# A change to a kernel

A Trainium2 kernel in raw Bass. Each change is traced through the code before it is run; then its result is given, and at the end why.

## The inputs

From the reference program:

~~~python
D_MODEL = 1024
BATCH = 1
SEQ = 256
DEPTH = 2
D_FF = 2816
EPS = 1e-6
Q_BLOCK = 128
NEG_INF = -1e30
MLA_HEADS = 8
MLA_NOPE_DIM = 64
MLA_ROPE_DIM = 32
MLA_V_DIM = 64
MLA_Q_RANK = 256
MLA_KV_RANK = 128
ROPE_BASE = 10000.0
DIFF_HEADS = 8
DIFF_HEAD_DIM = 32
POOL_WINDOWS = (2, 4, 8, 16)
POOL_GROUP = 128
POOL_WIDTH = POOL_GROUP * len(POOL_WINDOWS)
N_BRANCH = 3
BRANCH_WIDTH = 512
DIFF_QK = DIFF_HEADS * 2 * DIFF_HEAD_DIM
DIFF_V = DIFF_HEADS * 2 * DIFF_HEAD_DIM
GATE_WIDTH = N_BRANCH * D_MODEL
IN_SPLITS = (MLA_Q_RANK, MLA_KV_RANK, MLA_ROPE_DIM, DIFF_QK, DIFF_QK, DIFF_V, POOL_WIDTH, GATE_WIDTH)
IN_WIDTH = sum(IN_SPLITS)
SB_HEADS = 8
SB_HEAD_DIM = D_MODEL // SB_HEADS
SB_WIDTH = SB_HEADS * SB_HEAD_DIM
SB_BLOCK = 128
S5_WIDTH = D_MODEL // 2
S5_GROUP = 16
S5_GROUPS = S5_WIDTH // S5_GROUP
S5_STATE = 64
S5_DT_MIN = 1e-3
S5_DT_MAX = 1e-1
EVEN_IN = 4 * SB_WIDTH + 2 * S5_WIDTH
EVEN_MIX = SB_WIDTH + S5_WIDTH
GLA_HEADS = 4
GLA_KEY = D_MODEL // 2
def setup_inputs(seed=0):
    out = dict(first_inputs(seed))
    for name, value in second_inputs(seed + 1).items():
        if name != "x":
            out[name + "_2"] = value
    return out
def setup_inputs(seed=0):
    import zlib
    import numpy as np
    out = dict(_drawn_inputs(seed))
    spreads = {}
    factors = {'ffn1_norm': 3.031,
     'mla_q_norm': 8.0,
     'mla_kv_norm': 8.0,
     'pool_b': 5.53,
     'sb_q_norm_g_2': 8.0,
     'sb_k_norm_g_2': 8.0,
     's5_lambda_re_2': 64.0,
     's5_lambda_im_2': 32.856,
     's5_log_dt_2': 35.016,
     's5_b_re_2': 45.296,
     's5_b_im_2': 46.92,
     's5_c_re_2': 46.624,
     's5_c_im_2': 46.128,
     's5_b_glu_2': 25.773,
     'gla_o_norm_g_2': 17.35}
    for name, (base, spread) in spreads.items():
        noise = np.random.default_rng([zlib.crc32(name.encode()), seed]).standard_normal(out[name].shape)
        drawn = base * np.exp(spread * noise) if base else spread * noise
        out[name] = __import__('jax').numpy.asarray(drawn.astype(out[name].dtype))
    for name, factor in factors.items():
        out[name] = (out[name] * factor).astype(out[name].dtype)
    return out
~~~

## The kernel

This version passes the check below. Parts that the changes do not touch are left out, as marked.

~~~python
from contextlib import ExitStack
from itertools import accumulate
import numpy as np
import concourse.bass as bass
from concourse import mybir
ALU = mybir.AluOpType
ACT = mybir.ActivationFunctionType
AX = mybir.AxisListType
F32 = mybir.dt.float32
F32R = mybir.dt.float32r
I32 = mybir.dt.int32
P = 128
SEQ = 256
D = 1024
# ... lines 15 to 22 left out
SLOT_PARTS = (PIECES, 4, 2)
# ... lines 24 to 37 left out
T_TRI, T_CAUSAL, T_STRICT, T_CHUNK = 0, 128, 512, 640
T_SEG, T_CNT, T_INVF, T_SIGN = 768, 1024, 1088, 1089
T_TIME, T_IDENT, T_WIDTH = 1090, 1346, 1474
# ... lines 41 to 44 left out
S_CQ, S_CKV, S_DQ, S_UQ, S_UKV, S_DK, S_DV, S_POOL, S_GATE = 0, 1, 2, 4, 5, 6, 8, 10, 12
# ... lines 46 to 48 left out
QUAD = 32
KV_RANK = 128
# ... lines 51 to 87 left out
    def __init__(self, sem, base=0):
        self.sem, self.base = sem, base
    def __call__(self, count):
        return self.sem, self.base + count
class Core:
    def __init__(self, nc, ctx, weights):
# ... lines 94 to 97 left out
        sb = lambda name, shape, dt=F32: ctx.enter_context(nc.sbuf_tensor(name, shape, dt))
        self.raw = sb("w_raw", [P, RING, SLOT])
        self.vec = sb("vectors", [P, V_WIDTH])
        self.tab = sb("table", [P, T_WIDTH])
        self.constants = sb("constants", [P, 2])
        self.eps, self.quarter = self.constants[:, 0:1], self.constants[:, 1:2]
        self.wh = sb("w_high", [P, RING, SLOT + ROOM], F32R)
        self.wl = sb("w_low", [P, RING, SLOT + ROOM], F32R)
        self.rstd = sb("rstd", [P, SEQ + 2])
        self.h = sb("resid", [P, DT, SEQ])
        self.x = sb("x", [P, 2, DT, SEQ], F32R)
        self.xh, self.xl = self.x[:, 0], self.x[:, 1]
        self.sq = sb("scratch", [P, DT, SEQ])
        self.rt = sb("rms", [P, SEQ])
        self.dist = sb("distance", [P, 3 * P])
        self.cos, self.sin = sb("cos", [P, SEQ]), sb("sin", [P, SEQ])
        self.ones = sb("ones", [P, 5, P])
        self.ps = ctx.enter_context(nc.psum_tensor("ps", [P, 8, 512], F32))
        self.landed = [self.sem(f"landed{j}") for j in range(RING)]
        self.hi_made, self.lo_made, self.done = self.sem("hi_made"), self.sem("lo_made"), self.sem("bank_filled")
        self.resid_done, self.sq_made, self.sum_made, self.mean_made, self.root_made, self.rstd_made = (
            self.sem(s) for s in ("resid_done", "sq_made", "sum_made", "mean_made", "root_made", "rstd_made"))
        self.xh_made, self.xl_made, self.column_made = self.sem("xh_made"), self.sem("xl_made"), self.sem("column_made")
# ... lines 121 to 124 left out
    def sem(self, name):
        s = self.ctx.enter_context(self.nc.semaphore(name))
        self.sems.append(s)
        return s
    def bank(self, b, width=512):
        return self.ps[:, b, 0:width]
    def halves(self, b):
        return self.ps[:, b, :].rearrange("p (a t) -> p a t", a=2)
# ... lines 133 to 142 left out
    def dve_link(self, ins):
        self.links["dve"] += 1
        ins.then_inc(self.dve_chain, 1)
        self.nc.vector.wait_ge(self.dve_chain, self.links["dve"])
    def pool_link(self, ins):
        self.links["pool"] += 1
        ins.then_inc(self.pool_chain, 1)
        self.nc.gpsimd.wait_ge(self.pool_chain, self.links["pool"])
    def act_link(self, ins):
# ... lines 152 to 157 stand in the diff
        return self.rstd[:, SEQ + t:SEQ + t + 1]
    def made(self, n):
        return sum(SLOT_PARTS[:n + 1]) + max(n + 1 - len(SLOT_PARTS), 0)
# ... lines 161 to 165 left out
    def split_high(self, act, n):
# ... lines 167 to 173 left out
        act.activation(self.slot(self.wh, n)[:, f], self.slot(self.raw, n)[:, f], ACT.Copy).then_inc(self.hi_made, 1)
    def split_low(self, dve, n):
# ... lines 176 to 178 left out
        if n not in self.narrow:
            dve.tensor_tensor(self.slot(self.wl, n), self.slot(self.raw, n),
                              self.slot(self.wh, n).bitcast(F32), ALU.subtract).then_inc(self.lo_made, 1)
            return
        gained, gain, f = self.narrow[n]
        if f:
            dve.tensor_tensor(self.slot(self.wl, n)[:, 0:f], self.slot(self.raw, n)[:, 0:f],
                              self.slot(self.wh, n)[:, 0:f].bitcast(F32), ALU.subtract)
        dve.tensor_tensor(gained, self.slot(self.raw, n)[:, f:].rearrange("p (k n) -> p k n", k=DT),
                          gain.unsqueeze(2).to_broadcast([P, DT, QUAD]), ALU.mult).then_inc(self.lo_made, 1)
# ... lines 189 to 194 left out
        return (self.slot(w, n)[:, 0:kt * width].rearrange("p (k n) -> p k n", k=kt) for w in (self.wh, self.wl))
def exact3(pe, out, ah, al, bh, bl, start, stop):
# ... lines 197 to 202 stand in the diff
            k = 4 * half + q
            mm = pe.matmul(out[QUAD * q:QUAD * q + QUAD, :], w[:, k, :], x[:, k, :], start=(half == 0), stop=(half == 1),
                           skip_group_check=True)
    return mm
def first_parts(c, pe, n, k):
    parts = SLOT_PARTS[n]
    if n == 0:
        pe.wait_ge(c.xl_made, k + 1)
    if k % (DT // parts) == 0:
        pe.wait_ge(c.lo_made, sum(SLOT_PARTS[:n]) + k * parts // DT + 1)
def project(c, pe, bank, n, kt, norm=None, tokens=False, width=FC, x=None, midway={}):
# ... lines 214 to 238 left out
    for i, bank in enumerate(banks):
# ... lines 240 to 250 left out
B_SUM = 3
class Norm:
    def __init__(self, c, i, gain, fed, tokens=None, bank=B_SUM):
        self.c, self.gain, self.fed, self.spare, self.bank = c, gain, fed, c.rt, bank
# ... lines 255 to 259 left out
    def high(self, act, b):
# ... lines 261 to 265 left out
    def square(self, act, b):
        c = self.c
        act.activation(c.sq[:, 2 * b:2 * b + 2, :], c.h[:, 2 * b:2 * b + 2, :], ACT.Square).then_inc(c.sq_made, 1)
    def low(self, dve, b):
        c = self.c
        dve.wait_ge(*self.x_high(b + 1))
        for k in (2 * b, 2 * b + 1):
            ins = dve.scalar_tensor_tensor(out=c.xl[:, k, :], in0=c.h[:, k, :], scalar=self.gain[:, k:k + 1],
                                           in1=c.xh[:, k, :].bitcast(F32), op0=ALU.mult, op1=ALU.subtract)
        ins.then_inc(c.xl_made, 1)
    def square_more(self, act):
        pass
    def add_more(self, dve):
        pass
    def add_up(self, dve, sq):
        c = self.c
# ... lines 282 to 293 stand in the diff
    def root(self, act):
        c = self.c
        act.wait_ge(*self.averaged(1))
        act.activation(c.rt[:, :], c.bank(self.bank, SEQ), ACT.Sqrt, bias=c.eps[:, 0:1]).then_inc(c.root_made, 1)
    def reciprocal(self, dve):
        c = self.c
        dve.wait_ge(*self.rooted(1))
        dve.reciprocal(c.rstd[:, 0:SEQ], c.rt[:, :]).then_inc(c.rstd_made, 1)
        dve.wait_ge(*self.scaled(1))
    def columns(self, dve):
        c = self.c
        for t in range(2):
            f = slice(t * P, (t + 1) * P)
            ins = dve.tensor_tensor_reduce(self.spare[:, f], c.rstd[:, f], c.tab[:, T_IDENT:T_IDENT + P], 1.0, 0.0, ALU.mult,
                                           ALU.add, c.rstd[:, SEQ + t:SEQ + t + 1])
        ins.then_inc(c.column_made, 1)
class FirstNorm(Norm):
    LEFT = (0, 1, 4, 5)
    def square(self, act, b):
        c = self.c
        act.activation(c.sq[:, 2 * b:2 * b + 2, :], self.rows[:, 2 * b:2 * b + 2, :], ACT.Square).then_inc(c.sq_made, 1)
    def add(self, dve):
        sq = self.c.sq
        dve.wait_ge(*self.squared(4))
        dve.tensor_tensor(sq[:, 0:2, :], sq[:, 0:2, :], sq[:, 2:4, :], ALU.add)
        dve.tensor_tensor(sq[:, 4:6, :], sq[:, 4:6, :], sq[:, 6:8, :], ALU.add).then_inc(self.c.sum_made, 1)
    def average(self, pe, bank, sq):
        for k in self.LEFT:
            mm = pe.matmul(self.c.bank(bank, SEQ), self.c.ones[:, 0, :], sq[:, k, :], start=(k == 0), stop=(k == self.LEFT[-1]))
        return mm
class FinalNorm(Norm):
    def __init__(self, c, i, e, fed, tokens):
        super().__init__(c, i, e.gain, fed, tokens)
        self.e = e
    def square_more(self, act):
        c, e = self.c, self.e
        for k in range(DT):
            ins = act.activation(e.sq[:, k, :], c.h[:, k, :], ACT.Square, scale=e.vec[:, E_NORM + k:E_NORM + k + 1])
        ins.then_inc(e.sq_made, 1)
    def add_more(self, dve):
        dve.wait_ge(self.e.sq_made, 1)
        self.add_up(dve, self.e.sq).then_inc(self.e.sum_made, 1)
    def mean(self, pe):
        pe.wait_ge(self.e.sum_made, 1)
        self.average(pe, B_SUM + 1, self.e.sq).then_inc(self.c.mean_made, 1)
        pe.wait_ge(*self.summed(1))
        self.average(pe, B_SUM, self.c.sq).then_inc(self.e.first_mean, 1)
    def root(self, act):
        c, e = self.c, self.e
        act.wait_ge(*self.averaged(1))
        act.activation(e.mix[:, :], c.bank(B_SUM + 1, SEQ), ACT.Sqrt, bias=e.turn[:, 4:5]).then_inc(c.root_made, 1)
        act.wait_ge(e.first_mean, 1)
        act.activation(c.rt[:, :], c.bank(B_SUM, SEQ), ACT.Sqrt, bias=c.eps[:, 0:1]).then_inc(e.rooted, 1)
    def reciprocal(self, dve):
        c = self.c
        dve.wait_ge(*self.rooted(1))
        dve.reciprocal(c.rstd[:, 0:SEQ], self.e.mix[:, :]).then_inc(c.rstd_made, 1)
        dve.wait_ge(*self.scaled(1))
    def columns(self, dve):
# ... lines 353 to 360 left out
        dve.reciprocal(c.rstd[:, SEQ:SEQ + 2], e.turn[:, 0:2]).then_inc(c.column_made, 1)
    def first(self, dve):
        e = self.e
        dve.wait_ge(e.rooted, 1)
        dve.reciprocal(e.first[:, :], self.c.rt[:, :]).then_inc(e.first_made, 1)
# ... lines 366 to 377 left out
class Ffn:
    def __init__(self, c, b, i, base, units, norm, following, before, aside):
        self.c, self.b, self.base, self.units = c, b, base, units
        self.norm, self.next, self.before, self.aside = norm, following, before, aside
# ... lines 382 to 385 left out
    def scalar(self, act):
# ... lines 387 to 390 left out
        def high(s):
            act.wait_ge(*self.hid_made(s + 1))
            act.activation(b.hh[:, s % 2], b.up[:, :, :], ACT.Copy).then_inc(b.hid_high, 1)
# ... lines 394 to 420 left out
    def vector(self, dve):
# ... lines 422 to 438 left out
        def low(s):
# ... lines 440 to 515 left out
class FfnApart(Ffn):
# ... lines 517 to 586 left out
    def tensor(self, pe):
# ... lines 588 to 590 left out
        for s in range(FF_STEPS):
# ... lines 592 to 594 left out
            project(c, pe, B_GATE + s % 2, base + 2 * s, DT, norm=None if s else self.norm,
                    midway={DT // 2: mean} if s == 1 and base == 0 else {}).then_inc(c.done, 1)
# ... lines 597 to 622 left out
        sb = lambda n, shape, dt=F32: ctx.enter_context(c.nc.sbuf_tensor(f"ffn_{n}", shape, dt))
# ... lines 624 to 645 left out
def reduce_angle(dve, ln, ang, turns):
    ln(dve.tensor_scalar(turns, ang, 1.0 / TWO_PI, ROUND, ALU.mult, ALU.add))
    ln(dve.tensor_scalar(turns, turns, ROUND, None, ALU.subtract))
    for part in PI_PARTS:
        ln(dve.scalar_tensor_tensor(out=ang, in0=turns, scalar=-part, in1=ang, op0=ALU.mult, op1=ALU.add))
    ln(dve.tensor_scalar(ang, ang, PI_LOW, -PI_LOW, ALU.min, ALU.max))
class Setup(Nothing):
    def __init__(self, c, ctx, x, first, table, pos, vectors):
        self.c, self.x, self.first, self.table, self.pos, self.vectors, self.norm = c, x, first, table, pos, vectors, None
        sb = lambda n, shape, dt=F32: ctx.enter_context(c.nc.sbuf_tensor(f"setup_{n}", shape, dt))
        self.pos_i, self.pos_f = sb("pos_i", [P, SEQ], I32), sb("pos_f", [P, SEQ])
        self.posq_i, self.posq_f = sb("posq_i", [P, 2], I32), sb("posq_f", [P, 2])
        self.ang, self.turns, self.dist_n = sb("ang", [P, SEQ]), sb("turns", [P, SEQ]), sb("neg_dist", [P, 3 * P])
        self.room = sb("first", [P, DT, 2, SEQ])
        self.rows, self.weights = self.room[:, :, 0, :], self.room[:, :, 1, :]
        self.piece_in = [c.sem(f"piece_in{b}") for b in range(PIECES)]
        self.half_in, self.tables_in, self.angle_made, self.sines_made, self.ones_made = (
            c.sem(s) for s in ("half_in", "tables_in", "angle_made", "sines_made", "ones_made"))
    def arrived(self, b):
        return self.piece_in[b], 16 if b else 32
    def part(self, t, n, b):
        size = SLOT // SLOT_PARTS[n]
        return self.c.slot(t, n)[:, b * size:(b + 1) * size]
    def high_part(self, act, n, b):
        c = self.c
        raw = self.part(c.raw, n, b) if n else self.weights[:, b, :]
        act.activation(self.part(c.wh, n, b), raw, ACT.Copy).then_inc(c.hi_made, 1)
    def low_part(self, dve, n, b):
# ... lines 674 to 676 left out
        dve.tensor_tensor(self.part(c.wl, n, b), raw, self.part(c.wh, n, b).bitcast(F32), ALU.subtract).then_inc(c.lo_made, 1)
    def high(self, act, b):
        c = self.c
        act.wait_ge(*self.arrived(b))
        act.activation(c.xh[:, b, :], self.rows[:, b, :], ACT.Copy, scale=self.norm.gain[:, b:b + 1]).then_inc(c.xh_made, 1)
    def low(self, dve, b):
        c = self.c
        dve.wait_ge(c.xh_made, b + 1)
        dve.scalar_tensor_tensor(out=c.xl[:, b, :], in0=self.rows[:, b, :], scalar=self.norm.gain[:, b:b + 1],
                                 in1=c.xh[:, b, :].bitcast(F32), op0=ALU.mult, op1=ALU.subtract).then_inc(c.xl_made, 1)
    def sync(self, sp):
# ... lines 688 to 690 left out
        for b, s in enumerate((self.half_in, c.landed[1])):
# ... lines 692 to 696 left out
        sp.dma_start(self.pos_i[:, :], self.pos.to_broadcast([P, SEQ])).then_inc(self.tables_in, 16)
        with c.nc.allow_non_contiguous_dma(reason="256 positions, one a partition"):
            sp.dma_start(self.posq_i[:, :], self.pos.rearrange("o (a p) -> p (o a)", p=P)).then_inc(self.tables_in, 16)
        sp.dma_start(c.tab[:, :], self.table).then_inc(self.tables_in, 16)
        sp.dma_start(c.h[:, :, :], self.x).then_inc(c.resid_in, 16)
# ... lines 702 to 708 stand in the diff
        c = self.c
        act.dma_start(c.vec[:, 0:DT], self.vectors[:, 0:DT]).then_inc(self.piece_in[0], 16)
        act.preload_act_table(ACT.Sqrt)
        act.wait_ge(self.ones_made, 1)
        for b in range(PIECES):
            self.high(act, b)
            self.high_part(act, 0, b)
        for b in range(SLOT_PARTS[1]):
            if b % 2 == 0:
                act.wait_ge((self.half_in, c.landed[1])[b // 2], 16)
# ... lines 719 to 724 left out
    def tensor_first(self, pe):
        c = self.c
        pe.wait_ge(self.ones_made, 1)
        for _ in range(WARM):
            pe.matmul(c.bank(B_DOWN, P), c.ones[:, 0, :], c.ones[:, 1, :], start=True, stop=True)
    def first_vector(self, dve):
        c = self.c
        for b in range(PIECES):
            self.low(dve, b)
            self.low_part(dve, 0, b)
# ... lines 735 to 739 left out
    def vector(self, dve, s):
        c, ln, ang, turns = self.c, self.c.dve_link, self.ang[:, :], self.turns[:, :]
        if s == 3:
            dve.wait_ge(c.vec_in, 16)
            dve.wait_ge(self.tables_in, 48)
# ... lines 745 to 747 left out
        if s == 4:
            reduce_angle(dve, ln, ang, turns)
            dve.tensor_scalar(turns, ang, 0.5, None, ALU.mult).then_inc(self.angle_made, 1)
# ... lines 751 to 757 left out
        if s == 6:
            dve.wait_ge(self.sines_made, 2)
# ... lines 760 to 762 left out
    def scalar(self, act, s):
# ... lines 764 to 766 left out
        if s == 5:
            act.wait_ge(self.angle_made, 1)
            act.activation(c.sin[:, :], self.ang[:, :], ACT.Sin).then_inc(self.sines_made, 1)
            act.activation(c.cos[:, :], self.turns[:, :], ACT.Sin).then_inc(self.sines_made, 1)
BRANCH_ORDER = (0, 2, 1)
GATE_ORDER = (2, 0, 1)
B_S, B_POOL, B_T, B_O, B_SUMS, B_SPREAD = 2, 4, 6, 7, 3, 4
# ... lines 774 to 778 left out
def unit_of(n, part=0):
# ... lines 780 to 793 left out
    return next((v for v in range(u - 1, -1, -1) if unit_bank(v) == unit_bank(u)), None)
def emptied(u):
# ... lines 796 to 802 stand in the diff
    merged_low=4)
class MixerBuffers:
    def __init__(self, c, ctx):
        sb = lambda n, shape, dt=F32: ctx.enter_context(c.nc.sbuf_tensor(f"mix_{n}", shape, dt))
        self.arena = sb("arena", [P, 10, SEQ])
        self.kr = sb("k_rope", [P, SEQ])
        self.q, self.k, self.v = sb("q", [P, HEADS, SEQ]), sb("k", [P, HEADS, SEQ]), sb("v", [P, 2, HEADS * VD])
        self.dq, self.dk, self.dv = sb("dq", [P, 4, SEQ]), sb("dk", [P, 4, SEQ]), sb("dv", [P, 2, BR])
        self.pp = sb("pool_in", [P, 4, PAD + SEQ])
        self.sc, self.pr = sb("scores", [P, 2, 3 * P]), sb("probs", [P, 2, 3 * P])
        self.bias = sb("bias", [P, 2, 3 * P])
        self.pt = sb("probs_t", [P, 2, 3 * P])
        self.mx, self.nm, self.rs, self.rr = (sb(n, [P, 4]) for n in ("max", "neg_max", "row_sum", "inv_sum"))
# ... lines 816 to 821 left out
class Mixer:
    def __init__(self, c, m, l, base, units, norm, following):
        self.c, self.m, self.base, self.units, self.norm, self.next = c, m, base, units, norm, following
        self.resid = following.fed
        self.t = {n: Tally(m.sems[n], l * MIX_SEMS[n]) for n in MIX_SEMS}
        self.fold = m.pt[:, 1, 0:P]
# ... lines 828 to 833 stand in the diff
        return self.m.bias[:, 1, 0:P]
    def diff_root(self):
        return self.m.arena[:, 0, :]
    def gate(self, b, i):
        return (self.m.q, self.m.k, self.c.sq)[b][:, 2 * i:2 * i + 2, :]
# ... lines 839 to 842 left out
    def gpsimd(self, pool):
# ... lines 844 to 847 left out
        pool.wait_ge(*t["krope_step"](4))
# ... lines 849 to 855 left out
        pool.wait_ge(*t["q_roped"](1))
# ... lines 857 to 860 left out
        for i, (new, old) in enumerate(((pa, m.pp), (pb, pa), (pa, pb), (pb, pa))):
# ... lines 862 to 868 left out
    def scalar(self, act):
        c, m, t, base = self.c, self.m, self.t, self.base
        V = c.vec
        cq, ckv, nrm = m.arena[:, 0:2], m.arena[:, 2:3], m.arena[:, 3:6]
# ... lines 873 to 905 left out
        def copy_turned(a):
# ... lines 907 to 909 left out
            act.activation(m.pt[:, a % 2, :], c.bank(B_T, 3 * P), ACT.Copy).then_inc(t["turned_copied"].sem, 1)
# ... lines 911 to 913 left out
        def out_high(p):
            act.wait_ge(*t["pv_done"](2 * p + 2))
            act.activation(m.yh[:, p, :], c.bank(B_O, SEQ), ACT.Copy).then_inc(t["o_high"].sem, 1)
        after(S_CQ)
        self.norm.root(act)
        after(S_CKV)
# ... lines 920 to 927 stand in the diff
        act.activation(cqh[:, :, :], nrm[:, 0:2, :], ACT.Copy).then_inc(t["latent_hi"].sem, 1)
        act.activation(kvh[:, 0, :], nrm[:, 2, :], ACT.Copy).then_inc(t["latent_hi"].sem, 1)
        act.wait_ge(*t["krope_step"](3))
        act.activation(m.kr[:, :], c.bank(B_O, SEQ), ACT.Copy).then_inc(t["krope_step"].sem, 1)
        after(S_DQ + 1)
# ... lines 933 to 960 left out
        act.activation(m.ph[:, :, :], m.pp[:, :, PAD:], ACT.Copy).then_inc(t["pool_h"].sem, 1)
        def merged_high(i):
            act.wait_ge(*t["merged"](i + 5))
            o = m.yh[:, 2 * i:2 * i + 2, :] if i < 2 else m.ph[:, 2 * i - 4:2 * i - 2, :]
            act.activation(o, self.merged(i), ACT.Copy).then_inc(t["merged_high"].sem, 1)
        for n in range(S_BRANCH, S_OUT):
            if n == S_BRANCH:
                act.preload_act_table(ACT.Sqrt)
                act.wait_ge(*t["d_step"](2))
                act.activation(self.diff_root(), c.bank(B_SUMS, SEQ), ACT.Sqrt, bias=c.eps[:, 0:1], scale=1.0 / (2 * DH)).then_inc(t["d_step"].sem, 1)
# ... lines 971 to 974 left out
            if n == S_BRANCH + 1:
                act.wait_ge(*t["d_step"](6))
                act.activation(m.yh[:, 4:8, :], m.dk[:, :, :], ACT.Copy).then_inc(t["d_step"].sem, 1)
# ... lines 978 to 984 left out
    def vector(self, dve):
        c, m, t, base = self.c, self.m, self.t, self.base
        V, ln = c.vec, c.dve_link
        cq, ckv, nrm = m.arena[:, 0:2], m.arena[:, 2:3], m.arena[:, 3:6]
        rot, rcos = m.arena[:, 6:8], m.arena[:, 8:10]
# ... lines 990 to 1001 left out
                dve.tensor_tensor(m.kr[:, :], ps[:, 1, :], c.rstd[:, 0:SEQ], ALU.mult).then_inc(t["krope_step"].sem, 1)
# ... lines 1003 to 1039 left out
        def normalise(a):
            diff = a >= HEADS
            pr, rr = m.pr, m.rr
# ... lines 1043 to 1053 left out
            if diff:
                ln(ins)
                for j, cols in enumerate((slice(0, P), slice(P, 3 * P))):
                    ins = dve.scalar_tensor_tensor(out=pr[:, 0, cols], in0=pr[:, 0, cols], scalar=rr[:, j:j + 1],
                                                   in1=pr[:, 1, cols], op0=ALU.mult, op1=ALU.add)
            ins.then_inc(t["probs_made"].sem, 1)
        def take_out(a):
# ... lines 1061 to 1063 left out
            if a < HEADS:
                dve.wait_ge(*t["o_high"](p + 1))
                dve.tensor_tensor(m.yl[:, p, :], c.bank(B_O, SEQ), m.yh[:, p, :].bitcast(F32),
                                  ALU.subtract).then_inc(t["o_read"].sem, 1)
# ... lines 1068 to 1070 left out
        def halves():
            sums, spread, ones = self.half_sums(), self.half_spread(), m.bias[:, 0, QUAD:QUAD + 2]
            for i in range(2):
                rows = slice(P // 2 * i, P // 2 * i + P // 2)
                for x in range(2):
                    dve.memset(sums[rows, QUAD // 2 * x:QUAD // 2 * x + QUAD // 2], float(i == x))
            firsts = c.tab[:, T_IDENT:T_IDENT + P].rearrange("p (g two i) -> p two i g", two=2, i=QUAD // 2)[:, :, 0, :]
            ln(dve.tensor_reduce(ones, firsts, AX.X, ALU.add))
            dve.tensor_copy(spread.rearrange("p (two f) -> p two f", two=2),
                            ones.unsqueeze(2).to_broadcast([P, 2, P // 2])).then_inc(t["d_step"].sem, 1)
        def pool_average(g):
# ... lines 1082 to 1085 left out
            dve.scalar_tensor_tensor(out=m.pp[:, g, PAD:], in0=s[:, g, PAD:], scalar=1.0 / POOL_W[g], in1=m.pp[:, g, PAD:],
                                     op0=ALU.mult, op1=ALU.subtract).then_inc(t["pool_avg"].sem, 1)
        summed = m.pt[:, 0, DT * QUAD:DT * QUAD + QUAD]
        dve.tensor_reduce(summed, c.tab[:, T_IDENT:T_IDENT + P].rearrange("p (g i) -> p i g", i=QUAD), AX.X,
                          ALU.add).then_inc(t["fold_made"].sem, 1)
        dve.wait_ge(*t["fold_made"](1))
        dve.tensor_copy(self.fold.rearrange("p (g i) -> p g i", i=QUAD),
                        summed.unsqueeze(1).to_broadcast([P, 4, QUAD])).then_inc(t["fold_made"].sem, 1)
# ... lines 1094 to 1097 left out
        self.norm.reciprocal(dve)
        evac(S_CQ)
        evac(S_CKV)
        after(S_CQ)
# ... lines 1102 to 1121 stand in the diff
        dve.tensor_tensor(kvl[:, 0, :], nrm[:, 2, :], kvh[:, 0, :].bitcast(F32), ALU.subtract).then_inc(t["latent_lo"].sem, 1)
        self.norm.columns(dve)
        after(S_DQ)
        evac(S_DQ + 1)
        after(S_DQ + 1)
        q_rope = m.arena[:, 0:2]
        both = lambda x: x[:, :].unsqueeze(1).to_broadcast([P, 2, SEQ])
        dve.wait_ge(*t["read_a"](emptied(unit_of(S_UQ, 0))))
        dve.wait_ge(*t["krope_step"](4))
        turned(rot[:, :, :], rcos[:, :, :], q_rope, both(c.cos), both(c.sin))
        dve.tensor_tensor(m.q[:, HEADS // 2:HEADS // 2 + 2, :], rcos[:, :, :], rot[:, :, :], ALU.add).then_inc(t["q_roped"].sem, 1)
# ... lines 1133 to 1136 left out
        dve.tensor_tensor(m.nlam[:, :], m.nlam[:, :], V[:, V_INIT:V_INIT + 1], ALU.subtract).then_inc(t["lam_made"].sem, 1)
# ... lines 1138 to 1159 left out
        dve.tensor_tensor(m.pl[:, :, :], m.pp[:, :, PAD:], m.ph[:, :, :].bitcast(F32), ALU.subtract).then_inc(t["pool_l"].sem, 1)
        def merged_low(i):
# ... lines 1162 to 1164 left out
            dve.tensor_tensor(lo, self.merged(i), hi.bitcast(F32), ALU.subtract).then_inc(t["merged_low"].sem, 1)
# ... lines 1166 to 1207 left out
    def tensor(self, pe):
# ... lines 1209 to 1211 left out
        nrm, rot = m.arena[:, 3:6], m.arena[:, 6:8]
# ... lines 1213 to 1220 left out
        def plain(n, norm=None, midway={}):
            u = unit_of(n)
            b = bank_free(u)
            project(c, pe, b, base + n, DT, norm=norm, midway=midway).then_inc(c.done, 1)
# ... lines 1225 to 1228 left out
        def four_scores(a):
# ... lines 1230 to 1234 left out
            for q, o, k in blocks:
                for g in range(4):
                    pair, r = (a + g) // 2, slice(NOPE * (g % 2), NOPE * (g % 2) + NOPE)
                    pe.matmul(c.bank(B_S + g)[:, o], m.q[r, pair, q], m.k[r, pair, k], start=(q.start == 0), stop=False,
                              skip_group_check=True)
# ... lines 1240 to 1262 left out
        def pair_values(p):
# ... lines 1264 to 1266 left out
            for tile in range(2):
                for i in range(2):
# ... lines 1269 to 1273 left out
                    else:
                        pe.matmul(o[:, P:SEQ], v[:, 1, d], w[:, SEQ:3 * P], start=False, stop=True,
                                  skip_group_check=True).then_inc(t["pv_done"].sem, 1)
# ... lines 1277 to 1306 left out
        plain(S_CQ, norm=self.norm)
        n, u = base + S_CKV, unit_of(S_CKV)
        b = bank_free(u)
        wh, wl = c.weights_at(n, DT, KV_RANK)
        pe.wait_ge(c.lo_made, c.made(n))
        for kk in range(DT):
            exact3(pe, c.halves(b)[:, 0, :], wh[:, kk, :], wl[:, kk, :], c.xh[:, kk, :], c.xl[:, kk, :], kk == 0, kk == DT - 1)
# ... lines 1314 to 1336 stand in the diff
        wh, wl = c.weights_at(n, 2, HEADS * QK)
        for p in range(3):
            b = bank_free(unit_of(S_UQ, p))
# ... lines 1340 to 1410 left out
E_D, E_BG, O_NORM, O_BG, O_G = 66, 70, 74, 82, 86
# ... lines 1412 to 1419 left out
class Parameters:
# ... lines 1421 to 1435 left out
    def angles(self, eng, ln):
        E, T = self.vec, S5_TILES
# ... lines 1438 to 1457 left out
    def coefficient(self, eng, ln):
        E, T = self.vec, S5_TILES
        re, im = E[:, E_RE:E_RE + T], E[:, E_IM:E_IM + T]
        mul = lambda o, u, v: ln(eng.tensor_tensor(o, u, v, ALU.mult))
        add = lambda o, u, v: ln(eng.tensor_tensor(o, u, v, ALU.add))
# ... lines 1463 to 1512 left out
QK_SLOTS, PAIRS = 8, SB_HEADS // 2
EVEN_UNITS = ([(n, 0, "dve") for n in range(A_V)] + [(n, 0, "act") for n in range(A_V, A_GLU)]
              + [(A_GLU, p, "act") for p in range(2)] + [(n, 0, "resid") for n in range(A_OUT, EVEN_SLOTS)])
def even_unit(n, part=0):
# ... lines 1517 to 1519 left out
class EvenBuffers:
    def __init__(self, c, ctx):
        nc = c.nc
        new = lambda name, shape, dt=F32: nc.sbuf_tensor(f"even_{name}", shape, dt)
        with ExitStack() as inner:
            self.k = inner.enter_context(new("k", [P, SB_HEADS, SEQ]))
        self.oh = ctx.enter_context(new("o_high", [P, SB_HEADS, SEQ], F32R))
        sb = lambda *a: ctx.enter_context(new(*a))
        self.u = sb("u", [P, UT, SEQ])
        self.vec = sb("second_vectors", [P, E_WIDTH])
        self.za, self.rot = sb("za", [P, 8, SEQ]), sb("s5_rot", [P, 4 * SEQ])
        self.decay, self.turn, self.gain = sb("decay", [P, S5_TILES]), sb("turn", [P, S5_TILES]), sb("gain", [P, DT])
        with ExitStack() as inner:
            self.b = inner.enter_context(new("b_ahead", [P, UT, 2, P]))
        self.obl, self.obh = sb("ob_low", [P, UT, SEQ], F32R), sb("ob_high", [P, UT, SEQ], F32R)
        self.skip = sb("b_c", [P, UT, P])
        self.ident, self.mask = sb("ident", [P, P], F32R), sb("mask", [P, 2, P], F32R)
        self.mix, self.first = sb("both_means", [P, SEQ]), sb("first_rstd", [P, SEQ])
        self.cos = sb("cos", [P, S5_TILES, HALF])
        with ExitStack() as inner:
            sb = lambda *a: inner.enter_context(new(*a))
            self.q, self.c, self.sin = sb("q", [P, SB_HEADS, SEQ]), sb("c", [P, 2, 2, S5_TILES, 32]), sb("sin", [P, S5_TILES, HALF])
        self.sq = self.q
        with ExitStack() as inner:
            sb = lambda *a: inner.enter_context(new(*a))
            self.ol, self.v = sb("o_low", [P, SB_HEADS, SEQ], F32R), sb("v", [P, 2, D])
# ... lines 1546 to 1558 left out
        self.vec_in, self.gain_made, self.sq_made, self.sum_made, self.first_mean, self.rooted, self.first_made, self.h_made = (
            c.sem(f"even_{n}") for n in ("vec_in", "gain_made", "sq", "sum", "first_mean", "first_root", "first", "resid_normed"))
# ... lines 1561 to 1565 left out
class Tables(Nothing):
# ... lines 1567 to 1573 left out
    def fraction(self, dve, j):
        c, e, ln = self.c, self.e, self.c.dve_link
# ... lines 1576 to 1581 left out
        dve.tensor_tensor(frac, frac, self.spare, ALU.subtract).then_inc(e.frac_made, 1)
        dve.wait_ge(e.frac_made, j + 1)
    def turns(self, act, j):
# ... lines 1585 to 1591 left out
        act.activation(e.cos[:, t, :], self.mag, ACT.Sin, scale=-2 * PI_LOW, bias=c.quarter[:, 0:1]).then_inc(e.table_made, 1)
    def vector(self, dve, s):
        c, e = self.c, self.e
        ln, E = c.dve_link, e.vec
# ... lines 1596 to 1649 left out
    def tensor(self, pe, s):
# ... lines 1651 to 1655 left out
        if s == 7:
            pe.wait_ge(e.par.c_made, 1)
            B = e.vec[:, E_BS:E_BS + 2 * S5_TILES * 32].rearrange("p (c t n) -> p c t n", c=2, t=S5_TILES)
            for i in range(S5_TILES):
                q = 32 * (i % 4)
                o = c.bank(B_SUM)[q:q + 32, (i // 4) * P + q:(i // 4) * P + q + 32]
                for part in range(2):
                    mm = pe.matmul(o, B[:, part, i, :], e.c[:, 0, part, i, :], start=(part == 0), stop=(part == 1),
                                   skip_group_check=True)
# ... lines 1665 to 1672 left out
class Even:
# ... lines 1674 to 1676 left out
        sem = lambda n: c.sem(f"even_{n}")
# ... lines 1678 to 1686 left out
        halves = sum(u >= even_unit(n) for n in (A_V, A_V + 2))
# ... lines 1688 to 1724 left out
    def scalar(self, act):
        c, e, base = self.c, self.e, self.base
        E = e.vec
# ... lines 1728 to 1834 left out
        E, ln = e.vec, c.dve_link
# ... lines 1836 to 1956 left out
    def tensor(self, pe):
        c, e, base = self.c, self.e, self.base
        E = e.vec
# ... lines 1960 to 2022 left out
        def scores(p):
# ... lines 2024 to 2028 left out
            for i in range(2):
                h, z = 2 * p + i, self.score_banks(p)[:, i, :]
                pe.matmul(z[:, 0:SEQ], e.k[:, h, 0:P], e.q[:, h, :], start=True, stop=False, skip_group_check=True)
                pe.matmul(z[:, SEQ:3 * P], e.k[:, h, P:SEQ], e.q[:, h, P:SEQ], start=False, stop=False, skip_group_check=True)
                mm = pe.matmul(z.rearrange("p (a t) -> p a t", a=3)[:, 0:3:2, :], e.ident[:, :], e.mask[:, :, :], start=False,
                               stop=False, skip_group_check=True)
            mm.then_inc(self.scored, 1)
        def suffixes(p):
            tri, one = c.tab[:, T_TRI:T_TRI + P], c.ones[:, 4, :]
            pe.wait_ge(self.lost_made, p + 1)
            for i in range(2):
                z, l = self.score_banks(p)[:, i, :], e.logs[p % 2][:, i, :]
                pe.matmul(z[:, 0:SEQ], tri, l[:, 0:SEQ], start=False, stop=False, skip_group_check=True)
                pe.matmul(z[:, P:SEQ], one, l[:, SEQ:3 * P], start=False, stop=False, skip_group_check=True)
                mm = pe.matmul(z[:, SEQ:3 * P], tri, l[:, SEQ:3 * P], start=False, stop=True, skip_group_check=True)
# ... lines 2044 to 2056 left out
        for n in range(A_GLU):
# ... lines 2058 to 2062 left out
            else:
                project(c, pe, bank_free(even_unit(n)), base + n, DT, norm=None if n else self.norm, tokens=n >= A_Q,
                        midway={DT // 2: lambda: spread(j)} if 0 <= j < QK_SLOTS else {}).then_inc(c.done, 1)
# ... lines 2066 to 2104 left out
        sb = lambda name, shape, dt=F32: ctx.enter_context(c.nc.sbuf_tensor(f"odd_{name}", shape, dt))
# ... lines 2106 to 2117 left out
class Odd:
# ... lines 2119 to 2121 left out
        self.before = Tally(c.resid_done, 4 * 6)
        sem = lambda n: c.sem(f"odd_{n}")
# ... lines 2124 to 2157 left out
    def scalar(self, act):
# ... lines 2159 to 2190 left out
        for n in range(G_OUT):
# ... lines 2192 to 2212 left out
            if n == 2:
                act.wait_ge(self.gate_sum, 1)
                for h in range(H):
                    ins = act.activation(o.x[:, h, :], c.halves(3 + h // 2)[:, h % 2, :], ACT.Identity,
                                         bias=E[:, O_BG + h:O_BG + h + 1])
# ... lines 2218 to 2245 left out
    def vector(self, dve):
        c, o, base, E = self.c, self.o, self.base, self.E
        H, every, chunks, ln = GLA_HEADS, self.every, self.chunks, c.dve_link
# ... lines 2249 to 2259 left out
        def states(h):
            dve.wait_ge(self.ds_made, h + 1)
            dve.wait_ge(self.st_made, h + 1)
            for cc in (1, 2):
                ins = dve.scalar_tensor_tensor(out=st[:, cc, h, :], in0=st[:, cc - 1, h, :],
# ... lines 2265 to 2277 left out
        def part_low(h):
            dve.wait_ge(self.o_high, h + 1)
            for j in range(2):
                ins = dve.scalar_tensor_tensor(out=o.ol[:, 2 * h + j, :], in0=self.turned_bank(h)[:, j, :],
# ... lines 2282 to 2586 left out
def slots(parts):
    parts = [a for p in parts for a in p]
# ... lines 2589 to 2600 left out
    for at, parts in ((gate_at, tiles(gate, FC)), (up_at, tiles(up, FC)), (down_at, down)):
        for s, part in enumerate(parts):
# ... lines 2603 to 2667 left out
    for part, (bs, cs) in enumerate((("s5_b_re_2", "s5_c_re_2"), ("s5_b_im_2", "s5_c_im_2"))):
# ... lines 2669 to 2716 left out
~~~

## The check

Each version is built for the chip and then run in the instruction-level simulator with its race detector on. The run must end, and the outputs must be finite and agree with the reference within bounds. A version can fail by a data race, a semaphore race, a deadlock, NaN or inf, wrong values, a read of memory that it has not written, or a refusal by the build. The simulator fills memory that was never written with NaN and refuses most reads of bytes that still belong to an earlier tile. The race detector takes semaphore waits and drains, with what follows from them, as order. Queue order serves between TensorE's matmuls and transposes, except in the row-tile case below; on another engine it does not order a compute instruction's write after an earlier compute instruction's read, whatever the distance. It also counts as data races, when nothing orders them, two engines on one PSUM bank and 32-partition quadrant, reads included; two matmuls from different row tiles of one tiling mode into one bank and quadrant; and two Pool instructions in which different Q7 cores both read or both write the same 16 partitions, the cores being counted from each operand's start partition. A wait on an engine's compute instruction covers its earlier compute instructions. Most reads of SBUF or PSUM bytes last written under another tensor's name are refused, padding included.

## Change 1, to the kernel above

~~~diff
--- before.py
+++ after.py
@@ -152,6 +152,8 @@
         self.links["act"] += 1
         ins.then_inc(self.act_chain, 1)
         self.nc.scalar.wait_ge(self.act_chain, self.links["act"])
+    def share(self, i):
+        return self.ones[:, i, :].bitcast(F32R)
     def scale(self, n):
         return self.rstd[:, 0:SEQ].unsqueeze(1).to_broadcast([P, n, SEQ])
     def scale_column(self, t):
@@ -197,6 +199,11 @@
     pe.matmul(out, ah, bh, start=start, stop=False, skip_group_check=True)
     pe.matmul(out, ah, bl, start=False, stop=False, skip_group_check=True)
     return pe.matmul(out, al, bh, start=False, stop=stop, skip_group_check=True)
+def exact2(pe, out, a, bh, bl):
+    pe.matmul(out, a, bh, start=True, stop=False, skip_group_check=True)
+    return pe.matmul(out, a, bl, start=False, stop=True, skip_group_check=True)
+def sum_parts(sq):
+    return sq[:, 2, :].bitcast(F32R), sq[:, 3, :].bitcast(F32R)
 def four_columns(pe, out, w, x):
     for half in range(2):
         for q in range(4):
@@ -282,12 +289,15 @@
         for i in (0, 4):
             c.dve_link(dve.tensor_tensor(sq[:, i:i + 2, :], sq[:, i:i + 2, :], sq[:, i + 2:i + 4, :], ALU.add))
         c.dve_link(dve.tensor_tensor(sq[:, 0:2, :], sq[:, 0:2, :], sq[:, 4:6, :], ALU.add))
-        return dve.tensor_tensor(sq[:, 0, :], sq[:, 0, :], sq[:, 1, :], ALU.add)
+        c.dve_link(dve.tensor_tensor(sq[:, 0, :], sq[:, 0, :], sq[:, 1, :], ALU.add))
+        high, low = sum_parts(sq)
+        c.dve_link(dve.tensor_scalar(high, sq[:, 0, :], 1.0, None, ALU.mult))
+        return dve.tensor_tensor(low, sq[:, 0, :], high.bitcast(F32), ALU.subtract)
     def add(self, dve):
         dve.wait_ge(*self.squared(4))
         self.add_up(dve, self.c.sq).then_inc(self.c.sum_made, 1)
     def average(self, pe, bank, sq):
-        return pe.matmul(self.c.bank(bank, SEQ), self.c.ones[:, 0, :], sq[:, 0, :], start=True, stop=True)
+        return exact2(pe, self.c.bank(bank, SEQ), self.c.share(0), *sum_parts(sq))
     def mean(self, pe):
         pe.wait_ge(*self.summed(1))
         self.average(pe, self.bank, self.c.sq).then_inc(self.c.mean_made, 1)
@@ -702,7 +712,7 @@
     def gpsimd(self, pool):
         c = self.c
         for i, v in enumerate((1.0 / D, 1.0 / 256, 1.0 / 128, 1.0, -1.0)):
-            pool.memset(c.ones[:, i, :], v)
+            pool.memset(c.share(i), v)
         pool.memset(c.quarter[:, :], TWO_PI / 4)
         pool.memset(c.eps[:, :], EPS).then_inc(self.ones_made, 1)
     def first_scalar(self, act):
@@ -796,7 +806,8 @@
     return sum(x[2] == UNITS[u][2] for x in UNITS[:u + 1])
 MIX_SEMS = dict(
     read_a=emptied(unit_of(S_DV + 1, 1)), read_d=emptied(unit_of(S_OUT - 1, 1)), latent_sq=3, latent_sum=1, latent_rt=1,
-    latent_n=3, latent_hi=2, latent_lo=2, latent_diag=1, latent_wide=1, fold_made=2, krope_step=4, q_roped=1,
+    latent_split=2,
+    latent_n=3, latent_hi=2, latent_lo=2, fold_made=2, krope_step=4, q_roped=1,
     scored=16, scores_read=16, max_made=16, exped=16, probs_made=16, turned=16, turned_copied=16, pv_done=16, o_high=4,
     o_read=8, bias_made=8, lam_sum=1, lam_exp=1, lam_made=2, pool_zero=3, pool_step=4, pool_avg=4, pool_w=1, pool_y=4,
     pool_h=1, pool_l=1, gated=S_BRANCH - S_GATE, d_sq=4, d_step=8, merged=8, merged_high=4,
@@ -828,6 +839,9 @@
         c.narrow[base + S_CKV] = m.pt[:, 0, 0:DT * QUAD].rearrange("p (k n) -> p k n", k=DT), norm.gain, DT * KV_RANK
     def filled(self, u):
         return self.c.done, self.units + u + 1
+    def latent_parts(self):
+        a = self.m.arena
+        return a[:, 6:8, :].bitcast(F32R), a[:, 3:6:2, :].bitcast(F32R)
     def half_sums(self):
         return self.m.bias[:, 0, 0:QUAD]
     def half_spread(self):
@@ -920,8 +934,10 @@
         act.wait_ge(*t["read_d"](2))
         act.activation(nrm[:, 0:2, :], cq[:, :, :], ACT.Square).then_inc(t["latent_sq"].sem, 1)
         act.activation(nrm[:, 2, :], ckv[:, 0, :], ACT.Square).then_inc(t["latent_sq"].sem, 1)
+        act.wait_ge(*t["latent_sq"](3))
+        act.activation(self.latent_parts()[0], nrm[:, 0:3:2, :], ACT.Copy).then_inc(t["latent_split"].sem, 1)
         act.wait_ge(*t["latent_sum"](1))
-        act.activation(m.rs[:, :], c.bank(B_T, 4), ACT.Sqrt, bias=c.eps[:, 0:1]).then_inc(t["latent_rt"].sem, 1)
+        act.activation(m.arena[:, 6:8], c.halves(B_T), ACT.Sqrt, bias=c.eps[:, 0:1]).then_inc(t["latent_rt"].sem, 1)
         act.preload_act_table(ACT.Exp)
         after(S_DQ)
         act.wait_ge(*t["latent_n"](3))
@@ -1102,20 +1118,19 @@
         dve.wait_ge(*t["latent_sq"](2))
         dve.tensor_tensor(nrm[:, 0, :], nrm[:, 0, :], nrm[:, 1, :], ALU.add).then_inc(t["latent_sq"].sem, 1)
         after(S_CKV)
-        dve.wait_ge(*t["latent_rt"](1))
-        ln(dve.reciprocal(m.rr[:, :], m.rs[:, :]))
-        dve.tensor_tensor(rot[:, :, :].rearrange("p a t -> p (a t)").rearrange("p (a t) -> p a t", a=4),
-                          c.tab[:, T_IDENT:T_IDENT + P].unsqueeze(1).to_broadcast([P, 4, P]),
-                          m.rr[:, :].unsqueeze(2).to_broadcast([P, 4, P]), ALU.mult).then_inc(t["latent_diag"].sem, 1)
+        high, low = self.latent_parts()
+        dve.wait_ge(*t["latent_split"](1))
+        dve.tensor_tensor(low, nrm[:, 0:3:2, :], high.bitcast(F32), ALU.subtract).then_inc(t["latent_split"].sem, 1)
         dve.wait_ge(*t["krope_step"](1))
         turned(rcos[:, 1, :], rcos[:, 0, :], m.kr[:, :], c.cos[:, :], c.sin[:, :])
         dve.tensor_tensor(m.kr[:, :], rcos[:, 0, :], rcos[:, 1, :], ALU.add).then_inc(t["krope_step"].sem, 1)
-        dve.wait_ge(*t["latent_wide"](1))
+        dve.wait_ge(*t["latent_rt"](1))
+        ln(dve.reciprocal(rot[:, :, :], rot[:, :, :]))
         for i in range(2):
             dve.scalar_tensor_tensor(out=nrm[:, i, :], in0=cq[:, i, :], scalar=V[:, V_QN + i:V_QN + i + 1],
-                                     in1=c.halves(B_T)[:, 0, :], op0=ALU.mult, op1=ALU.mult).then_inc(t["latent_n"].sem, 1)
+                                     in1=rot[:, 0, :], op0=ALU.mult, op1=ALU.mult).then_inc(t["latent_n"].sem, 1)
         dve.scalar_tensor_tensor(out=nrm[:, 2, :], in0=ckv[:, 0, :], scalar=V[:, V_KVN:V_KVN + 1],
-                                 in1=c.halves(B_T)[:, 1, :], op0=ALU.mult, op1=ALU.mult).then_inc(t["latent_n"].sem, 1)
+                                 in1=rot[:, 1, :], op0=ALU.mult, op1=ALU.mult).then_inc(t["latent_n"].sem, 1)
         evac(S_DQ)
         dve.wait_ge(*t["latent_hi"](2))
         dve.tensor_tensor(cql[:, :, :], nrm[:, 0:2, :], cqh[:, :, :].bitcast(F32), ALU.subtract).then_inc(t["latent_lo"].sem, 1)
@@ -1314,23 +1329,18 @@
         self.norm.mean(pe)
         four_columns(pe, c.halves(b)[:, 1, :], c.narrow[n][0], c.h).then_inc(c.done, 1)
         def latent_sums():
-            pe.wait_ge(*t["latent_sq"](3))
-            for i, part in enumerate((0, 2)):
-                for x in range(2):
-                    mm = pe.matmul(c.bank(B_T)[:, 2 * i + x:2 * i + x + 1], nrm[:, part, x * P:(x + 1) * P],
-                                   c.ones[:, 1 + i, 0:1], start=True, stop=True)
+            pe.wait_ge(*t["latent_split"](2))
+            high, low = self.latent_parts()
+            for i in range(2):
+                mm = exact2(pe, c.halves(B_T)[:, i, :], c.share(1 + i), high[:, i, :], low[:, i, :])
             mm.then_inc(t["latent_sum"].sem, 1)
-        def latent_factors():
-            pe.wait_ge(*t["latent_diag"](1))
-            pe.matmul(c.bank(B_T), c.ones[:, 3, :], rot[:, :, :].rearrange("p a t -> p (a t)"), start=True,
-                      stop=True).then_inc(t["latent_wide"].sem, 1)
         def key_sum():
             pe.wait_ge(*t["fold_made"](2))
             pe.wait_ge(*t["krope_step"](2))
             pe.matmul(c.bank(B_O, SEQ), self.fold, m.kr[:, :], start=True, stop=True).then_inc(t["krope_step"].sem, 1)
         plain(S_DQ)
         latent_sums()
-        plain(S_DQ + 1, midway={3: latent_factors, 6: key_sum})
+        plain(S_DQ + 1, midway={6: key_sum})
         n = base + S_UQ
         pe.wait_ge(c.lo_made, c.made(n))
         pe.wait_ge(*t["latent_lo"](2))
~~~

### Trace

1. The hunks in order.
 - `share(i)`: a float32r view of `ones[:, i]`.
 - `exact2`: two matmuls into one output. `sum_parts`: float32r views of `sq[:, 2]` and `sq[:, 3]`.
 - `Norm.add_up`: the last add becomes linked, then high and low parts go to `sq` rows 2 and 3. `average` uses `exact2`.
 - The five Pool memsets write through `share(i)`.
 - `MIX_SEMS`: `latent_split=2` added, `latent_diag` and `latent_wide` removed.
 - `latent_parts`: high is arena 6:8, low is arena 3 and 5.
 - ACT: a Copy into the high part, and the Sqrt now reads all of bank `B_T` (6) into arena 6:8.
 - DVE: the reciprocal of `m.rs` and the diagonal are removed. A low-part subtraction and an in-place reciprocal of `rot` are added, and the three products read `rot`.
 - PE: `latent_sums` uses `exact2` in the two halves of bank 6, and `latent_factors` is removed.

2. `share` and the memsets. The values 1/1024, 1/256, 1/128, 1 and -1 are powers of two, so rounding to float32r changes nothing. Both operands of `exact2` are float32r, written under that dtype: memset for `ones`, DVE or ACT output for `high` and `low`. Remaining float32 readers (`tensor_first`, `FirstNorm.average`, `c.ones[:, 4, :]` in `suffixes`) pair float32 with float32 and see the same bits. The bytes stay under the tensor name `ones`. Does a Pool memset accept float32r? The Trainium skill does not say. The element is four bytes in SBUF, with an aligned start. This stays a small build risk.

3. `add_up`. Does the write of `sq[:, 2]` overtake the read of rows 2:4? The add with `i=0` reads `sq[:, 2:4]` and goes through `dve_link`, which waits for its completion. The same wait covers row 3. The sum into row 0 is now linked before `high` reads it, and `high` is linked before `low` reads it. The returned instruction carries `sum_made`, incremented once as before, so the Tally counts stand. `dve_chain` counts by itself through `links["dve"]`.

4. `average`. PE waits `summed(1)`, which covers both parts. First matmul start=True, second stop=True, same output of 256 columns, K=128: no second row tile. The increment is on the second, so ACT reads the complete mean. `high + low` restores the sum to far better than the bound. `FirstNorm` overrides both `add` and `average` and keeps rows 0, 1, 4, 5 in float32, so the inherited `mean` is consistent. `FinalNorm` calls `add_up` on `e.sq` and on `c.sq`, and `average` on each into banks 4 and 3; both have their parts written before `e.sum_made` and `summed(1)`.

5. Who writes `sq` rows 2 and 3 after PE reads them? The next squares follow the next residual, which follows PE work issued after the mean. Printed `gate` writes of `c.sq` follow projections that come later on PE. Whether a left-out user such as the aside's spare buffer touches these rows cannot be settled from the print.

6. Latent squares. ACT increments `latent_sq` to 1 and 2, DVE waits 2, adds row 1 into row 0 and makes 3. ACT waits 3 and then copies `nrm[:, 0:3:2, :]` (arena 3 and 5) to arena 6:8, making `latent_split` 1. The shape is [128, 2, 256] on both sides. A stepped slice of this kind already appears as `[:, 0:3:2, :]` on `z`. Other printed uses of arena 6:8 are the rotations at `turned(rot[...])`, much later in a mixer; an earlier mixer's are ordered by its output chain.

7. DVE waits split(1), then `tensor_tensor(low, nrm[:, 0:3:2, :], high, ...)`. Input and output are the same elements at the same addresses, so an elementwise pass is sound. It makes split 2, matching the constant 2. All inputs start at partition 0. PE waits split(2) before reading either part.

8. Bank 6. For `i=0`, start then stop into columns 0:256; for `i=1`, start clears the written bits of the whole bank but no data, as the Trainium skill's PSUM page states. Group 0 is already complete and takes no further add, so its numbers survive. Stationary `share(1)` is 1/256 for cq and `share(2)` is 1/128 for ckv: both means correct, repeated on all 128 output partitions. That makes the old diagonal broadcast needless.

9. ACT waits `latent_sum(1)`, then Sqrt writes arena 6:8 over `high`. Readers of `high`: PE, covered by the sum, and DVE's subtraction, covered because PE had waited split(2). ACT's own earlier write is covered by the same chain. [128, 2, 256] from `halves(B_T)` matches `m.arena[:, 6:8]`, float32. Copy sits in every table set, so the Sqrt set is not disturbed.

10. DVE waits `latent_rt(1)`, and `ln(dve.reciprocal(rot, rot))` completes before the products. They write `nrm` rows 0, 1, 2. Rows 0 and 2 were read by PE, finished before `latent_sum`. Row 1 was read by the DVE add; its increment to 3 led to ACT's split 1, which DVE waited for. The later `turned(rot...)` overwrites `rot` after `latent_hi(2)`, which follows `latent_n(3)`.

11. PSUM conflict in bank 6. The only reader of the latent sums is now ACT's Sqrt. PE's next mixer work after `S_DQ + 1` waits `latent_lo(2)`, downstream of `latent_rt`. The `key_sum` matmul uses bank 7. No overlap.

12. Deadlock. Cycle test: ACT split 1 needs DVE's `latent_sq` 3, issued before `after(S_CKV)`. DVE split 2 needs split 1. PE sums need split 2, after `plain(S_DQ)`. ACT's root needs the sums. DVE makes `krope_step` 2 before it waits `latent_rt`, so PE's `key_sum` at k=6 is fed. The removed `latent_factors` at k=3 goes with its only wait. `after(S_CKV)` on DVE now precedes what PE's sums need; a wait there on PE completions up to `S_DQ` would still be met, as `plain(S_DQ)` comes first. Its body is left out.

13. Removed initial writes. `m.rs` and `m.rr` were filled in all four columns by the old latent code. Does `normalise` now read a column never written? For the differential heads four sums exist (two components, two blocks). For the other heads the reciprocal's width lies in left-out lines; if it took all four columns, two would be unwritten at the first head. The printed differential use indexes `rr[:, j:j + 1]`, showing nothing either way.

14. Weighing. No printed line gives a fault. The riskiest new access is ACT's Sqrt into arena 6:8 over the split part, closed by `act.wait_ge(*t["latent_sum"](1))`. Remaining doubts are the unseen width of the reciprocal on `rs`, hidden users of `sq` rows 2 and 3, and the float32r memset. The forecast is that the version passes.

Verdict before the run: it passes the check (chance of passing: 80 in 100).

### Result

The version was refused by the build.

~~~text
AssertionError: memset: ap has dtype dt.float32r, which MEMSET cannot write (the compiler back end fails NEFF generation with NCC_IXCG864, an ISA check); memset a float32 bitcast of the access pattern instead, ap.bitcast(dt.float32), which fills it with the constant's float32 bits (a float32r matmul truncates the low 12 mantissa bits of whatever the tile holds)
  line 2723, in kernel: model_kernel(nc, *args, out)
  line 2563, in model_kernel: @block.gpsimd
  line 2565, in _: setup.gpsimd(pool)
  line 715, in gpsimd: pool.memset(c.share(i), v)
~~~

## Why change 1 failed

Another version passed the same check. Against the failing version (the hunks that bear on the fault; 8 others are left out):

~~~diff
--- before.py
+++ after.py
@@ -107,11 +107,13 @@
         self.h = sb("resid", [P, DT, SEQ])
         self.x = sb("x", [P, 2, DT, SEQ], F32R)
         self.xh, self.xl = self.x[:, 0], self.x[:, 1]
+        with ExitStack() as inner:
+            self.parts = inner.enter_context(nc.sbuf_tensor("sum_parts", [P, 2, SEQ], F32R))
         self.sq = sb("scratch", [P, DT, SEQ])
         self.rt = sb("rms", [P, SEQ])
         self.dist = sb("distance", [P, 3 * P])
         self.cos, self.sin = sb("cos", [P, SEQ]), sb("sin", [P, SEQ])
-        self.ones = sb("ones", [P, 5, P])
+        self.ones, self.shares = sb("ones", [P, 2, P]), sb("shares", [P, 3, P], F32R)
         self.ps = ctx.enter_context(nc.psum_tensor("ps", [P, 8, 512], F32))
         self.landed = [self.sem(f"landed{j}") for j in range(RING)]
         self.hi_made, self.lo_made, self.done = self.sem("hi_made"), self.sem("lo_made"), self.sem("bank_filled")
@@ -153,7 +155,7 @@
         ins.then_inc(self.act_chain, 1)
         self.nc.scalar.wait_ge(self.act_chain, self.links["act"])
     def share(self, i):
-        return self.ones[:, i, :].bitcast(F32R)
+        return self.shares[:, i, :]
     def scale(self, n):
         return self.rstd[:, 0:SEQ].unsqueeze(1).to_broadcast([P, n, SEQ])
     def scale_column(self, t):
@@ -669,8 +668,8 @@
         self.room = sb("first", [P, DT, 2, SEQ])
         self.rows, self.weights = self.room[:, :, 0, :], self.room[:, :, 1, :]
         self.piece_in = [c.sem(f"piece_in{b}") for b in range(PIECES)]
-        self.half_in, self.tables_in, self.angle_made, self.sines_made, self.ones_made = (
-            c.sem(s) for s in ("half_in", "tables_in", "angle_made", "sines_made", "ones_made"))
+        self.half_in, self.tables_in, self.angle_made, self.sines_made, self.ones_made, self.shares_made = (
+            c.sem(s) for s in ("half_in", "tables_in", "angle_made", "sines_made", "ones_made", "shares_made"))
     def arrived(self, b):
         return self.piece_in[b], 16 if b else 32
     def part(self, t, n, b):
@@ -711,10 +710,14 @@
         sp.dma_start(c.h[:, :, :], self.x).then_inc(c.resid_in, 16)
     def gpsimd(self, pool):
         c = self.c
-        for i, v in enumerate((1.0 / D, 1.0 / 256, 1.0 / 128, 1.0, -1.0)):
-            pool.memset(c.share(i), v)
+        for i, v in enumerate((1.0 / D, -1.0)):
+            pool.memset(c.ones[:, i, :], v)
         pool.memset(c.quarter[:, :], TWO_PI / 4)
         pool.memset(c.eps[:, :], EPS).then_inc(self.ones_made, 1)
+        pool.wait_ge(self.ones_made, 1)
+        for i, n in enumerate((D, 256, KV_RANK)):
+            ins = pool.tensor_scalar(c.share(i), c.ones[:, 0, :], float(D) / n, None, ALU.mult)
+        ins.then_inc(self.shares_made, 1)
     def first_scalar(self, act):
         c = self.c
         act.dma_start(c.vec[:, 0:DT], self.vectors[:, 0:DT]).then_inc(self.piece_in[0], 16)
@@ -737,6 +740,7 @@
         pe.wait_ge(self.ones_made, 1)
         for _ in range(WARM):
             pe.matmul(c.bank(B_DOWN, P), c.ones[:, 0, :], c.ones[:, 1, :], start=True, stop=True)
+        pe.wait_ge(self.shares_made, 1)
     def first_vector(self, dve):
         c = self.c
         for b in range(PIECES):
~~~

The rule that decides the case comes from the message: MEMSET cannot write an access pattern of dtype float32r. The change makes `share(i)` return `self.ones[:, i, :].bitcast(F32R)`, and turns `pool.memset(c.ones[:, i, :], v)` into `pool.memset(c.share(i), v)`. The first trip of that loop, with `i` = 0 and `v` = 1/1024, stops the build. The values play no part, since the assertion names the dtype. In the passing kernel the same five constants went into `ones` as plain float32, which protected them.

The repair keeps memset on float32: `pool.memset(c.ones[:, i, :], v)` for 1/1024 and -1. It declares `shares` as float32r and fills it with `pool.tensor_scalar(c.share(i), c.ones[:, 0, :], float(D) / n, None, ALU.mult)`. That gives 1/1024 times 1, 4 and 8, so 1/1024, 1/256 and 1/128, the three weights the means need. `pool.wait_ge(self.ones_made, 1)` orders the source before these reads, and `pe.wait_ge(self.shares_made, 1)` orders PE after the writes. This is a cure: no memset of float32r remains there, and the float32r weights come from a compute instruction. The message says nothing about the other float32r views, in `sum_parts` and `latent_parts`. The repair also declares a float32r tensor named `sum_parts`; its other hunks are left out, and whether those views would have been refused is not shown.

On a chip. The build refuses this version, so no program exists and nothing reaches a chip.

The trace in hindsight. Step 2 went wrong. It wrote that the operands were "float32r, written under that dtype: memset for `ones`" and so counted the memset as a legal producer. It then asked whether a Pool memset accepts float32r, and answered only with element size and start alignment. Those say nothing about the dtypes an opcode may write. The printed diff showed the point to weigh: the one edit in that hunk changes a memset destination from float32 to float32r, and every other printed memset writes a float32 tensor. Knowledge of the builder gives the rule.

Step 14 ranked ACT's Sqrt as the riskiest access and put the memset last among the doubts, although it was the only new operand whose legality had been left open. Its sentence that no printed line gives a fault is false, since `pool.memset(c.share(i), v)` is printed in the diff and is the refused line. The count in step 7 (`latent_split` reaching 2) and the 1/256 and 1/128 weights in step 8 hold, but the refused version was never run.

To carry over. When a change gives an existing memset a float32r view as its destination, check that MEMSET may write that dtype, apart from whether the values are exact or the address is aligned. The accepted form here fills float32 by memset and makes the float32r copy with a compute instruction.
